# A change to a kernel

A Trainium2 kernel in raw Bass for eight cores. Each change is traced through the code before it is run; then its result is given, and at the end why.

## The inputs

From the reference program:

~~~python
D_MODEL = 1024
BATCH = 8
SEQ = 4096
DEPTH = 1
D_MIX = D_MODEL
D_A = D_MIX // 2
D_B = D_MIX - D_A
N_HEADS_A = 4
HEAD_DIM_A = D_A // N_HEADS_A
CHUNK = 128
POOL_WINDOWS = (2, 4, 8, 16)
N_POOL_GROUPS = len(POOL_WINDOWS)
POOL_GROUP_DIM = D_B // N_POOL_GROUPS
D_FF = 4 * D_MODEL
N_MOD = 6
EPS = 1e-6
def setup_inputs(seed: int = 0) -> dict:
    key = jax.random.key(seed)
    ks = jax.random.split(key, 20)
    f32 = jnp.float32
    nrm = lambda k, shape, scale: jax.random.normal(k, shape, f32) * scale
    return {
        "x": nrm(ks[0], (BATCH, SEQ, D_MODEL), 1.0),
        "c": nrm(ks[1], (BATCH, D_MODEL), 1.0),
        "w_ada": nrm(ks[2], (D_MODEL, N_MOD * D_MODEL), 0.5 * D_MODEL ** -0.5),
        "b_ada": nrm(ks[3], (N_MOD * D_MODEL,), 0.01),
        "norm1_pre": 1.0 + nrm(ks[4], (D_MODEL,), 0.02),
        "norm1_post": 1.0 + nrm(ks[5], (D_MODEL,), 0.02),
        "w_in": nrm(ks[6], (D_MODEL, 2 * D_A + D_B), D_MODEL ** -0.5),
        "w_spatial": nrm(ks[7], (N_HEADS_A, CHUNK, CHUNK), 0.5 * CHUNK ** -0.5),
        "b_spatial": 1.0 + nrm(ks[8], (N_HEADS_A, CHUNK), 0.02),
        "ln_v_gain": 1.0 + nrm(ks[9], (D_A,), 0.02),
        "ln_v_bias": nrm(ks[10], (D_A,), 0.02),
        "w_pool": nrm(ks[11], (N_POOL_GROUPS, POOL_GROUP_DIM, POOL_GROUP_DIM), POOL_GROUP_DIM ** -0.5),
        "b_pool": nrm(ks[12], (N_POOL_GROUPS, POOL_GROUP_DIM), 0.02),
        "pool_scale": 1.0 + nrm(ks[13], (D_B,), 0.02),
        "w_out": nrm(ks[14], (D_MIX, D_MODEL), D_MIX ** -0.5),
        "norm2_pre": 1.0 + nrm(ks[15], (D_MODEL,), 0.02),
        "norm2_post": 1.0 + nrm(ks[16], (D_MODEL,), 0.02),
        "w_fc1": nrm(ks[17], (DEPTH, D_MODEL, D_FF), D_MODEL ** -0.5)[0],
        "w_fc2": nrm(ks[18], (D_FF, D_MODEL), D_FF ** -0.5),
    }
~~~

## The kernel

This version passes the check below. Parts that the changes do not touch are left out, as marked.

~~~python
import contextlib
import numpy as np
import concourse.bass as bass
import concourse.mybir as mybir
from concourse.bass_utils import run_bass_kernel_spmd
F32 = mybir.dt.float32
BF16 = mybir.dt.bfloat16
I32 = mybir.dt.int32
AF = mybir.ActivationFunctionType
ALU = mybir.AluOpType
D = 1024
SEQ = 4096
T = 256
NJ = 32
EPS = 1e-6
C_C, C_N1, C_N2, C_LG, C_LB, C_BP, C_PS, C_RC, C_BA, C_BB = 0, 8, 16, 24, 28, 32, 36, 40, 104, 136
NCV = 40 + 64 + 32 + 4
G1, SH1, G2, SH2 = 32, 0, 40, 16
ADA = (4, 5, 6, 7, 0, 1, 2, 3, 8, 9, 10, 11)
NB = len(ADA)
LATE = (4, 3, 5)
CH_COL = {0: 0, 1: 8, 3: 16, 4: 24}
MB = (6, 7)
FB = (4, 5)
STEADY = {3: 3, 4: 4, 5: 5, 6: 6, 8: 8, 10: 10, 11: 11, 13: 13, 14: 14, 15: 15}
FIRST = {0: 4, 1: 5, 2: 6, 4: 8, 6: 10, 7: 11, 13: 13, 14: 14, 15: 15}
def stage(i, jp):
    return (FIRST if i == 0 else STEADY).get(jp, 0)
class Count:
    def __init__(self, sem):
        self.sem = sem
        self.n = 0
    def up(self, ins):
        self.n += 1
        ins.then_inc(self.sem, 1)
    def wait(self, e):
        e.wait_ge(self.sem, self.n)
SEMS = (
    "l_cv", "l_g1", "l_g2", "l_bt", "l_ws", "l_mk", "l_id", "l_wp", "l_win0", "l_win1", "l_wzT", "l_psb", "l_wout",
    "l_fc1_0", "l_fc1_1", "l_fc1_2", "l_fc1_3",
    "l_wa0", "l_wa1", "l_wa2", "l_wa3", "l_wa4", "l_wa5", "l_wa6", "l_wa7", "l_wa8", "l_wa9", "l_ba0", "l_ba1", "l_x0", "l_x1", "l_x2", "st_x0", "st_x1", "st_x2",
    "f2p0", "f2p1", "f2p2", "f2p3", "f2w0", "f2w1", "f2w2", "f2w3", "f2r0", "f2r1", "f2r2", "f2r3",
    "p_ada", "p_col", "p_red", "p_bt", "p_tr", "p_z", "p_u", "p_v", "p_sp", "p_fold", "p_o", "p_fc1", "p_fc2",
    "a_th", "a_wsp", "a_sq1", "a_sq2", "a_h1", "a_h2", "a_t1", "a_t2", "a_z", "a_u", "a_vg", "a_vq",
    "a_sqm", "a_relu", "a_sqf",
    "d_sc", "d_scb", "d_unit", "d_gb", "d_row", "d_gp", "d_mc", "d_wm", "d_bt", "d_step", "d_r1", "d_r2", "d_h1", "d_h2", "d_t1",
    "d_t2", "d_zc", "d_yb", "d_fold", "d_bb", "d_rm", "d_ssms", "d_ssfs", "d_rf", "d_rv", "d_vn", "d_evs", "d_gm", "d_res", "d_gf", "d_resf",
    "g_init", "g_ya", "g_hid",
)
def build(NT=16):
    S_ = NT * T
    nc = bass.Bass("TRN2", target_bir_lowering=False)
    def dt_in(name, shape):
        return nc.dram_tensor(name, shape, F32, kind="ExternalInput").ap()
    x_d = dt_in("x", [S_, D])
    cvec_d = dt_in("cvec", [128, NCV])
    n1pb_d = dt_in("n1pb", [128, D])
    n2pb_d = dt_in("n2pb", [128, D])
    bspb_d = dt_in("bspb", [128, 512])
    mask_d = dt_in("mask", [128, 512])
    wspT_d = dt_in("wspT", [128, 512])
    ident_d = dt_in("ident", [128, 128])
    wpool_d = dt_in("wpool", [128, 512])
    wzT_d = dt_in("wzT", [128, 4096])
    psb_d = dt_in("psb", [128, 512])
    bada_d = dt_in("bada", [1, 2048])
    wada_d = dt_in("wada", [128, 8 * 3072])
    wadb_d = dt_in("wadb", [128, 8 * 3072])
    win_d = dt_in("w_in", [128, 8 * 1024])
    wout_d = dt_in("w_out", [128, 8 * 1024])
    fc1_d = dt_in("w_fc1", [128, 4 * 8 * 1024])
    fc2_d = dt_in("w_fc2", [4096, D])
    out_d = nc.dram_tensor("out", [S_, D], F32, kind="ExternalOutput").ap()
    fc2s_d = nc.dram_tensor("fc2s", [4096, D], BF16, kind="Internal").ap()
    with contextlib.ExitStack() as st:
        def sb(name, shape, dt):
            return st.enter_context(nc.sbuf_tensor(name, shape, dt))
        w_in_sb = sb("w_in_sb", [128, 8, 1536], BF16)
        w_out_sb = sb("w_out_sb", [128, 8, 1024], BF16)
        fc1_sb = sb("fc1_sb", [128, 4, 8, 1024], BF16)
        fc2buf = sb("fc2buf", [128, 4, 2, 1024], BF16)
        wsp_sb = sb("wsp_sb", [128, 4, 128], BF16)
        wpool_sb = sb("wpool_sb", [128, 4, 128], BF16)
# ... lines 84 to 98 left out
        Z = sb("Z", [128, 4, 272], F32)
# ... lines 100 to 103 left out
        rl = sb("rl", [128, 2, 512], F32)
        hid = sb("hid", [128, 3, 512], BF16)
        ps = st.enter_context(nc.psum_tensor("ps", [128, 8, 512], F32))
        S = {n: st.enter_context(nc.semaphore(n)) for n in SEMS}
        def bank_bf(b):
            return ps[:, b, :].bitcast(BF16)
        def stg4(ti):
            return tmp[:, ti, :] if ti < 2 else vg[:, ti - 2, :]
        def xs(slot, s):
            return xb[:, slot, s * 1024:(s + 1) * 1024]
        top = [0]
        def smcol(n):
            a = top[0]
            top[0] += n
            assert top[0] <= 96
            return a
# ... lines 120 to 137 left out
        def home8(slot):
            if slot >= 8:
                return fc2buf[:, 2 * slot - 16:2 * slot - 14, :, :].rearrange("p a j n -> p (a j n)").bitcast(F32)
            return fc1_flat[:, slot * 4096:(slot + 1) * 4096].bitcast(F32)
        def wa_stage(n):
            return home8(n % 8).rearrange("p (k c) -> p k c", c=256)
        PAIR_HOME = ((4, 5, 6, 7), (0, 1, 2, 3), (8, 9, 2, 3))
        def unit(v, k):
            return home8(PAIR_HOME[v][k // 2])[:, (k % 2) * 1024:(k % 2 + 1) * 1024]
        def home_loads(slot, v, j):
            first = len([n for n in range(NB) if n % 8 == slot])
            return first + len([1 for a in range(3) for b in range(4) if (a, b) <= (v, j) and PAIR_HOME[a][b] == slot])
        def ada_bank(n):
            return (4, 5)[n % 2] if n < 10 else (2, 3)[n % 2]
        def is_gate(n):
            return ADA[n] // 4 == 2
        def rows_upto(n):
            return min(n, 8)
        def fc1_home(c):
            return (c + 2) % 4
        def rows2(dram, i):
            return dram[i * T:(i + 1) * T, :].rearrange("(s p) d -> p s d", p=128)
        def slab_rows(dram, q):
            return dram[q * 256:(q + 1) * 256, :].rearrange("(j p) n -> p j n", p=128)
        def wb_tile(q):
            return 1 + (q + q // 4) % 4
        def from_host(G):
            return G // 16 <= wb_tile(G % 16)
        def writes_back(G):
            return G >= 0 and G // 16 == wb_tile(G % 16)
        def slab_loads(G):
            same = range(G % 4, G + 1, 4)
            first = len([g for g in same if from_host(g)])
            return first, len(same) - first
        def slab_writes(G):
            return len([g for g in range(G % 4, G + 1, 4) if writes_back(g)])
        def slab_free(e, G):
            if G >= 4:
                e.wait_ge(S["p_fc2"], G - 3)
                if writes_back(G - 4):
                    e.wait_ge(S["f2w%d" % (G % 4)], 16 * slab_writes(G - 4))
        def sp_slab(e, G):
            if G >= 16 * NT or from_host(G):
                return
            q = G % 16
            slab_free(e, G)
            e.wait_ge(S["f2w%d" % (q % 4)], 16 * slab_writes(16 * wb_tile(q) + q))
            e.dma_start(out=fc2buf[:, G % 4, :, :], in_=slab_rows(fc2s_d, q)).then_inc(S["f2r%d" % (G % 4)], 16)
        def sp_write_back(e, G):
            if G >= 16 * NT or not writes_back(G):
                return
            e.wait_ge(S["f2p%d" % (G % 4)], 16 * slab_loads(G)[0])
            e.dma_start(out=slab_rows(fc2s_d, G % 16), in_=fc2buf[:, G % 4, :, :]).then_inc(S["f2w%d" % (G % 4)], 16)
        def sp_store(e, i, s):
            e.wait_ge(S["d_resf"], 4 * i + 2 * s + 2)
            at = i * T + s * 128
            e.dma_start(out=out_d[at:at + 128, :], in_=xs(i % 3, s)).then_inc(S["st_x%d" % (i % 3)], 16)
        def sp_x_load(e, i):
            if i >= 3:
                e.wait_ge(S["st_x%d" % (i % 3)], 32 * (i // 3))
            e.dma_start(out=xb[:, i % 3, :].rearrange("p (s d) -> p s d", s=2),
                        in_=rows2(x_d, i)).then_inc(S["l_x%d" % (i % 3)], 16)
        def sp_ada(e, n):
            if n >= 8:
                e.wait_ge(S["p_ada"], n - 7)
            e.dma_start(out=wa_stage(n), in_=wada_v[:, n, :, :]).then_inc(S["l_wa%d" % (n % 8)], 16)
        def sp_late(e, v, j):
            slot = PAIR_HOME[v][j]
            if v < 2:
                e.wait_ge(S["p_ada"], slot + 1 + (8 if v == 1 else 0))
            elif slot == 2:
                e.wait_ge(S["d_unit"], 15)
            elif slot == 3:
                e.wait_ge(S["p_red"], 2)
            e.dma_start(out=home8(slot), in_=wadb_v[:, v, j, :]).then_inc(S["l_wa%d" % slot], 16)
        def sync_program(e):
# ... lines 214 to 252 left out
            for sl in range(min(3, NT)):
                e.wait_ge(S["st_x%d" % sl], 32 * len(range(sl, NT, 3)))
        def pool_slab(e, G):
            if G >= 16 * NT or not from_host(G):
                return
            slab_free(e, G)
            if G < 4:
                e.wait_ge(S["d_unit"], 19 if G < 2 else 21)
            e.dma_start(out=fc2buf[:, G % 4, :, :], in_=slab_rows(fc2_d, G % 16)).then_inc(S["f2p%d" % (G % 4)], 16)
        def pool_fc1(e, c):
            if c % 2 == 0:
                e.wait_ge(S["d_unit"], 5 if c == 0 else 13)
            else:
                e.wait_ge(S["p_red"], c)
            e.dma_start(out=fc1_sb[:, fc1_home(c), :, :].rearrange("p k n -> p (k n)"),
                        in_=fc1_v[:, c, :]).then_inc(S["l_fc1_%d" % c], 16)
        def pool_mix(e, i, m):
            if m == 8:
                for s in range(2):
                    e.wait_ge(S["d_evs"], 2 * i + s + 1)
                    if s == 0:
                        e.wait_ge(S["a_u"], 2 * i + 2)
                        if i > 0:
                            e.wait_ge(S["p_o"], 4 * i)
                    e.tensor_tensor(out=yT[:, 0:4, s * 128:(s + 1) * 128], in0=tmpS[:, s, :, :],
                                    in1=ubf[:, :, s * 128:(s + 1) * 128], op=ALU.mult).then_inc(S["g_ya"], 1)
        def gpsimd_program(e):
# ... lines 280 to 283 left out
            e.dma_start(out=ident[:], in_=ident_d[:, :]).then_inc(S["l_id"], 16)
            e.wait_ge(S["p_ada"], 6)
            for hh in range(2):
                e.dma_start(out=w_in_sb[:, hh * 4:(hh + 1) * 4, 0:1024],
# ... lines 288 to 293 left out
            pool_slab(e, 1)
            for i in range(NT):
                for jp in range(16):
                    n = 16 * i + jp
                    e.wait_ge(S["a_relu"], n + 1)
                    if n >= 3:
                        e.wait_ge(S["p_fc2"], n - 2)
                    e.tensor_tensor(out=hid[:, jp % 3, :], in0=rl[:, jp % 2, :], in1=rl[:, jp % 2, :],
                                    op=ALU.mult).then_inc(S["g_hid"], 1)
                    if jp >= 2:
                        pool_slab(e, n + 2)
                    elif n == 1:
                        pool_slab(e, 2)
                        pool_slab(e, 3)
                        pool_fc1(e, 2)
                    if n == 3:
                        pool_fc1(e, 3)
                    if i + 1 < NT:
                        pool_mix(e, i + 1, stage(i, jp))
                pool_slab(e, 16 * i + 18)
                pool_slab(e, 16 * i + 19)
        def pe_transposes(e, n, act_h, dve_h, act_t, dve_t, i):
            for s in range(2):
                e.wait_ge(S[act_h] if s == 0 else S[dve_h], i + 1)
                if n == 1 and i > 0:
                    e.wait_ge(S["a_t2"] if s == 0 else S["d_t2"], i)
                if n == 2:
                    e.wait_ge(S["d_gm"], 4 * i + 4)
                for k in range(8):
                    ins = e.transpose(out=bank_bf(MB[s])[:, k * 128:(k + 1) * 128],
                                      in_=hbf[:, s, k * 128:(k + 1) * 128], identity=ident[:])
                ins.then_inc(S["p_tr"], 1)
        def pe_mix(e, i, m):
            hT = hP[:, i % 2]
            if m == 4:
                pe_transposes(e, 1, "a_h1", "d_h1", "a_t1", "d_t1", i)
            elif m == 5:
                e.wait_ge(S["a_t1"], i + 1)
                e.wait_ge(S["d_t1"], i + 1)
                for gp_ in range(2):
                    for gg in range(2):
                        g = gp_ * 2 + gg
                        for k in range(8):
                            ins = e.matmul(ps[:, MB[gp_], gg * T:(gg + 1) * T],
                                           lhsT=w_in_sb[:, k, 1024 + g * 128:1024 + (g + 1) * 128],
                                           rhs=hT[:, k, :], start=(k == 0), stop=(k == 7))
                    ins.then_inc(S["p_z"], 1)
            elif m == 6:
                for cp in range(2):
                    e.wait_ge(S["a_z"], 2 * i + cp + 1)
                    for cc in range(2):
                        c = cp * 2 + cc
                        for k in range(8):
                            ins = e.matmul(ps[:, MB[cp], cc * T:(cc + 1) * T], lhsT=w_in_sb[:, k, c * 128:(c + 1) * 128],
                                           rhs=hT[:, k, :], start=(k == 0), stop=(k == 7))
                    ins.then_inc(S["p_u"], 1)
                for s in range(2):
                    e.wait_ge(S["a_u"], 2 * i + s + 1)
                    for k in range(8):
                        ins = e.matmul(ps[:, MB[s], :], lhsT=hT[:, k, s * 128:(s + 1) * 128],
                                       rhs=w_in_sb[:, k, 512:1024], start=(k == 0), stop=(k == 7))
                    ins.then_inc(S["p_v"], 1)
            elif m == 8:
                for s in range(2):
                    e.wait_ge(S["d_vn"], 2 * i + s + 1)
                    e.wait_ge(S["a_vg"], 2 * i + s + 1)
                    for h in range(4):
                        ins = e.matmul(ps[:, MB[s], h * 128:(h + 1) * 128], lhsT=vn[:, s, h * 128:(h + 1) * 128],
                                       rhs=wsp_sb[:, h, :], start=True, stop=True)
                    ins.then_inc(S["p_sp"], 1)
            elif m in (10, 11):
                s = m - 10
                if s == 0:
                    e.wait_ge(S["g_ya"], 2 * i + 2)
                    e.wait_ge(S["d_yb"], 4 * i + 4)
                for hf in range(2):
                    if s == 1:
                        e.wait_ge(S["d_gm"], 4 * i + hf + 1)
                    for k in range(8):
                        ins = e.matmul(ps[:, MB[hf], :], lhsT=yT[:, k, s * 128:(s + 1) * 128],
                                       rhs=w_out_sb[:, k, hf * 512:(hf + 1) * 512], start=(k == 0), stop=(k == 7))
                    ins.then_inc(S["p_o"], 1)
            elif m == 15:
                pe_transposes(e, 2, "a_h2", "d_h2", "a_t2", "d_t2", i)
        def pe_fc2(e, i, jp):
            n = 16 * i + jp
            sl = n % 4
            e.wait_ge(S["g_hid"], n + 1)
            if from_host(n):
                e.wait_ge(S["f2p%d" % sl], 16 * slab_loads(n)[0])
            else:
                e.wait_ge(S["f2r%d" % sl], 16 * slab_loads(n)[1])
            if jp == 0 and i > 0:
                e.wait_ge(S["d_gf"], 4 * i)
            for jj in range(2):
                j = jp * 2 + jj
                for s in range(2):
                    for hf in range(2):
                        ins = e.matmul(ps[:, 2 * s + hf, :], lhsT=hid[:, jp % 3, jj * T + s * 128:jj * T + (s + 1) * 128],
                                       rhs=fc2buf[:, sl, jj, hf * 512:(hf + 1) * 512], start=(j == 0), stop=(j == NJ - 1))
            ins.then_inc(S["p_fc2"], 1)
        def pe_ada(e, n):
            bank = ada_bank(n)
            e.wait_ge(S["l_wa%d" % (n % 8)], 16 * (n // 8 + 1))
            if n >= 10:
                e.wait_ge(S["d_fold"], 32)
            elif n >= 2:
                e.wait_ge(S["d_row"], n - 1)
            if is_gate(n):
                at = (ADA[n] % 4) * 256
                for k in range(8):
                    e.matmul(ps[:, bank, 0:256], lhsT=scb[:, k, :], rhs=wa_stage(n)[:, k, :], start=(k == 0), stop=False)
                e.wait_ge(S["l_ba0"], 16)
                e.matmul(ps[:, bank, 0:256], lhsT=ones[0:1, :], rhs=bada_row[:, at:at + 256],
                         start=False, stop=True).then_inc(S["p_ada"], 1)
                return
            for k in range(8):
                ins = e.matmul(ps[0:1, bank, 0:256], lhsT=scv[:, k:k + 1], rhs=wa_stage(n)[:, k, :],
                               start=(k == 0), stop=(k == 7))
            ins.then_inc(S["p_ada"], 1)
        def pe_ada_col(e, n):
            b = ADA[n]
            row = rows_upto(n)
            e.wait_ge(S["d_row"], row + 1)
            col0 = CH_COL[b // 4] + (b % 4) * 2
            for q in range(2):
                ins = e.matmul(ps[:, 0, col0 + q:col0 + q + 1], lhsT=mrow[0:1, row % 2, q * 128:(q + 1) * 128],
                               rhs=ones[0:1, 0:1], start=True, stop=True)
            ins.then_inc(S["p_col"], 1)
        def pe_late(e, v):
            e.wait_ge(S["d_unit"], 8 * v + 8)
            acc = unit(v, 7)
            if v < 2:
                e.wait_ge(S["d_mc"], 1)
                col0 = CH_COL[LATE[v]]
                for j in range(8):
                    ins = e.matmul(ps[:, 0, col0 + j:col0 + j + 1], lhsT=acc[:, j * 128:(j + 1) * 128], rhs=ones[:, 0:1],
                                   start=True, stop=True)
            else:
                e.wait_ge(S["a_vg"], 4)
                for hf in range(2):
                    ins = e.matmul(ps[:, MB[hf], :], lhsT=ones[:, :], rhs=acc[:, hf * 512:(hf + 1) * 512],
                                   start=True, stop=True)
            ins.then_inc(S["p_red"], 1)
        def pe_fold(e, k):
            if k == 0:
                e.wait_ge(S["l_wzT"], 16)
                e.wait_ge(S["l_wp"], 16)
            if k >= 2:
                e.wait_ge(S["d_fold"], 4 * (k - 1))
            for g in range(4):
                ins = e.matmul(ps[:, 2 + k % 2, g * 128:(g + 1) * 128], lhsT=wzT[:, g, k * 128:(k + 1) * 128],
                               rhs=wpool_sb[:, g, :], start=True, stop=True)
            ins.then_inc(S["p_fold"], 1)
        FOLD_AT = {2: (0, 1, 2, 3), 3: (4, 5), 4: (6, 7)}
        def tensor_program(e):
# ... lines 450 to 457 left out
            e.wait_ge(S["d_wm"], 1)
            e.matmul(ps[:, 1, :], lhsT=ones[:, :], rhs=vg[:, 0, :], start=True, stop=True).then_inc(S["p_bt"], 1)
            pe_ada_col(e, 7)
            e.wait_ge(S["l_id"], 16)
# ... lines 462 to 474 left out
            pe_mix(e, 0, 10)
            pe_mix(e, 0, 11)
            pe_late(e, 0)
            pe_mix(e, 0, 15)
            pe_late(e, 1)
            for i in range(NT):
                h2T = hP[:, i % 2]
                for jp in range(16):
                    n = 16 * i + jp
                    if jp == 0:
                        e.wait_ge(S["a_t2"], i + 1)
                        e.wait_ge(S["d_t2"], i + 1)
                    if n >= 2:
                        e.wait_ge(S["a_relu"], n - 1)
                    elif n == 0:
                        e.wait_ge(S["d_mc"], 4)
                        e.wait_ge(S["d_gp"], 4)
                    if i == 0 and jp % 4 == 0:
                        e.wait_ge(S["l_fc1_%d" % (jp // 4)], 16)
                    for jj in range(2):
                        j = jp * 2 + jj
                        for k in range(8):
                            ins = e.matmul(ps[:, FB[jp % 2], jj * T:(jj + 1) * T], lhsT=fc1_sb[:, fc1_home(jp // 4), k, (j % 8) * 128:(j % 8 + 1) * 128],
                                           rhs=h2T[:, k, :], start=(k == 0), stop=(k == 7))
                    ins.then_inc(S["p_fc1"], 1)
                    if jp >= 2:
                        pe_fc2(e, i, jp - 2)
                    if n == 3:
                        pe_late(e, 2)
                    if n == 4:
                        e.wait_ge(S["d_gp"], 6)
                    if i + 1 < NT:
                        pe_mix(e, i + 1, stage(i, jp))
                pe_fc2(e, i, 14)
                pe_fc2(e, i, 15)
        def act_norm_h(e, i, r_ready, r_ap, done):
            e.wait_ge(S[r_ready], i + 1)
            if done == "a_h2" or i > 0:
                e.wait_ge(S["p_tr"], 4 * i + (2 if done == "a_h2" else 0))
            e.activation(out=hbf[:, 0, :], in_=xs(i % 3, 0), func=AF.Identity, scale=r_ap[:, 0:1]).then_inc(S[done], 1)
        def act_norm_t(e, i, n, gcol, shcol, done):
            e.wait_ge(S["p_tr"], 4 * i + 2 * n - 1)
            for k in range(8):
                ins = e.activation(out=hP[:, i % 2, k, 0:128], in_=bank_bf(MB[0])[:, k * 128:(k + 1) * 128],
                                   func=AF.Identity, scale=mc[:, gcol + k:gcol + k + 1], bias=mc[:, shcol + k:shcol + k + 1])
            ins.then_inc(S[done], 1)
        def act_mix(e, i, m):
            slot = i % 3
            if m == 1:
                e.wait_ge(S["l_x%d" % slot], 16 * (i // 3 + 1))
                for s in range(2):
                    if s == 1:
                        e.wait_ge(S["a_sq1"], 2 * i + 1)
                    e.activation(out=junk[:, 0:2, :].rearrange("p a c -> p (a c)"), in_=xs(slot, s), func=AF.Square,
                                 accum_out=sm[:, c_ss1 + s:c_ss1 + s + 1]).then_inc(S["a_sq1"], 1)
            elif m == 3:
                act_norm_h(e, i, "d_r1", r1, "a_h1")
            elif m == 4:
                act_norm_t(e, i, 1, G1, SH1, "a_t1")
            elif m == 5:
                if i > 0:
                    e.wait_ge(S["d_zc"], i)
                    e.wait_ge(S["d_yb"], 4 * i)
                for gp_ in range(2):
                    e.wait_ge(S["p_z"], 2 * i + gp_ + 1)
                    e.activation(out=Z[:, 2 * gp_:2 * gp_ + 2, 16:272],
                                 in_=ps[:, MB[gp_], :].rearrange("p (g t) -> p g t", g=2),
                                 func=AF.Identity).then_inc(S["a_z"], 1)
            elif m == 6:
                for cp in range(2):
                    e.wait_ge(S["p_u"], 2 * i + cp + 1)
                    if i > 0:
                        e.wait_ge(S["g_ya"], 2 * i)
                    e.activation(out=ubf[:, 2 * cp:2 * cp + 2, :].rearrange("p c t -> p (c t)"), in_=ps[:, MB[cp], :],
                                 func=AF.Gelu_apprx_tanh).then_inc(S["a_u"], 1)
                for s in range(2):
                    e.wait_ge(S["p_v"], 2 * i + s + 1)
                    if i == 0:
                        e.wait_ge(S["a_wsp"], 1)
                        e.wait_ge(S["p_bt"], 1)
                    elif s == 0:
                        e.wait_ge(S["d_res"], 4 * i)
                        if i > 1:
# ... lines 558 to 561 left out
                    e.activation(out=junk[:, 2 + s, :], in_=vg[:, s, :], func=AF.Square,
                                 accum_out=sm[:, c_vq + s:c_vq + s + 1]).then_inc(S["a_vq"], 1)
            elif m in (10, 11):
                s = m - 10
                for hf in range(2):
                    n = 4 * i + 2 * s + hf
                    e.wait_ge(S["p_o"], n + 1)
                    if s == 1 and hf == 0:
                        e.wait_ge(S["d_ssms"], 2 * i + 1)
                    e.activation(out=junk[:, 2 + hf, :], in_=ps[:, MB[hf], :], func=AF.Square,
                                 accum_out=sm[:, c_ssm + hf:c_ssm + hf + 1]).then_inc(S["a_sqm"], 1)
            elif m == 13:
                for s in range(2):
                    e.wait_ge(S["d_res"], 4 * i + 2 * s + 2)
                    if s == 1:
                        e.wait_ge(S["a_sq2"], 2 * i + 1)
                    elif i + 1 < NT:
                        e.wait_ge(S["a_sq1"], 2 * i + 4)
                    e.activation(out=junk[:, 0:2, :].rearrange("p a c -> p (a c)"), in_=xs(slot, s), func=AF.Square,
                                 accum_out=sm[:, c_ss2 + s:c_ss2 + s + 1]).then_inc(S["a_sq2"], 1)
            elif m == 14:
                act_norm_h(e, i, "d_r2", r2, "a_h2")
            elif m == 15:
                act_norm_t(e, i, 2, G2, SH2, "a_t2")
        def scalar_program(e):
            e.wait_ge(S["l_cv"], 16)
            e.activation(out=sm[:, c_th:c_th + 8], in_=cv[:, C_C:C_C + 8], func=AF.Tanh, scale=0.5).then_inc(S["a_th"], 1)
            e.wait_ge(S["g_init"], 2)
            act_mix(e, 0, 1)
            act_mix(e, 0, 3)
            e.wait_ge(S["d_wm"], 1)
            e.activation(out=wsp_sb[:].rearrange("p h t -> p (h t)"), in_=vg[:, 0, :],
                         func=AF.Identity).then_inc(S["a_wsp"], 1)
            e.wait_ge(S["d_mc"], 2)
            act_mix(e, 0, 4)
            act_mix(e, 0, 5)
            act_mix(e, 0, 6)
            act_mix(e, 0, 10)
            act_mix(e, 0, 11)
            act_mix(e, 1, 1)
            act_mix(e, 0, 13)
            act_mix(e, 0, 14)
            e.wait_ge(S["d_mc"], 4)
            act_mix(e, 0, 15)
            act_mix(e, 1, 3)
            for i in range(NT):
                for jp in range(16):
                    n = 16 * i + jp
                    e.wait_ge(S["p_fc1"], n + 1)
                    if n >= 2:
                        e.wait_ge(S["g_hid"], n - 1)
                    e.activation(out=rl[:, jp % 2, :], in_=ps[:, FB[jp % 2], :], func=AF.Relu).then_inc(S["a_relu"], 1)
                    if i + 1 < NT:
                        act_mix(e, i + 1, stage(i, jp))
                    if jp == 12 and i + 2 < NT:
                        act_mix(e, i + 2, 1)
                e.wait_ge(S["p_fc2"], 16 * i + 16)
                if i > 0:
                    e.wait_ge(S["d_ssfs"], i)
                for b_ in range(4):
                    if b_ >= 2:
                        e.wait_ge(S["a_sqf"], 4 * i + b_ - 1)
                    elif i + 1 < NT:
                        e.wait_ge(S["a_sqm"], 4 * (i + 1) + 3 + b_)
                    e.activation(out=junk[:, 2 + b_ % 2, :], in_=ps[:, b_, :], func=AF.Square,
                                 accum_out=sm[:, c_ssf + b_:c_ssf + b_ + 1]).then_inc(S["a_sqf"], 1)
        def dve_rstd(e, step, src, c0, n, inv_d, ready):
            vv, r = sm[:, c0:c0 + n], sm[:, c0 + n:c0 + 2 * n]
            t, u = sm[:, c0 + 2 * n:c0 + 3 * n], sm[:, c0 + 3 * n:c0 + 4 * n]
            step.up(e.tensor_scalar(out=vv, in0=src, scalar1=inv_d, scalar2=EPS, op0=ALU.mult, op1=ALU.add))
            step.wait(e)
            step.up(e.tensor_scalar(out=r.bitcast(I32), in0=vv.bitcast(I32), scalar1=-0.5, scalar2=1597463007.0,
                                    op0=ALU.mult, op1=ALU.add))
            for it in range(2):
                step.wait(e)
                step.up(e.tensor_tensor(out=t, in0=r, in1=r, op=ALU.mult))
                step.wait(e)
                step.up(e.scalar_tensor_tensor(out=u, in0=t, scalar=-0.5, in1=vv, op0=ALU.mult, op1=ALU.mult))
                step.wait(e)
                ins = e.scalar_tensor_tensor(out=r, in0=u, scalar=1.5, in1=r, op0=ALU.add, op1=ALU.mult)
                if it == 0:
                    step.up(ins)
                else:
                    ins.then_inc(S[ready], 1)
        def dve_norm_h(e, i, r_ready, r_ap, done):
            e.wait_ge(S[r_ready], i + 1)
            if done == "d_h2" or i > 0:
                e.wait_ge(S["p_tr"], 4 * i + (2 if done == "d_h2" else 0))
            e.tensor_scalar(out=hbf[:, 1, :], in0=xs(i % 3, 1), scalar1=r_ap[:, 1:2], scalar2=None,
                            op0=ALU.mult).then_inc(S[done], 1)
        def dve_norm_t(e, i, n, gcol, shcol, done):
            e.wait_ge(S["p_tr"], 4 * i + 2 * n)
            for k in range(8):
                ins = e.tensor_scalar(out=hP[:, i % 2, k, 128:256], in0=bank_bf(MB[1])[:, k * 128:(k + 1) * 128],
                                      scalar1=mc[:, gcol + k:gcol + k + 1], scalar2=mc[:, shcol + k:shcol + k + 1],
                                      op0=ALU.mult, op1=ALU.add)
            ins.then_inc(S[done], 1)
        def dve_pooling(e, step, i, g):
# ... lines 660 to 662 left out
            src = Z[:, g, :]
            e.wait_ge(S["a_z"], 2 * i + (1 if g < 2 else 2))
            if g > 0:
                e.wait_ge(S["d_yb"], 4 * i + g)
            for k in range(m):
# ... lines 668 to 671 left out
                if k < m - 1:
                    step.up(e.tensor_tensor(out=dst[:, lo:272], in0=src[:, lo:272], in1=src[:, lo - sh:272 - sh],
                                            op=ALU.add))
                else:
                    step.up(e.scalar_tensor_tensor(out=dst[:, lo:272], in0=src[:, lo:272], scalar=bias,
                                                   in1=src[:, lo - sh:272 - sh], op0=ALU.add, op1=ALU.add))
                src = dst
            step.wait(e)
            if i > 0:
                e.wait_ge(S["p_o"], 4 * i)
            ins = e.scalar_tensor_tensor(out=yT[:, 4 + g, :], in0=Z[:, g, 16:272], scalar=-1.0 * w, in1=src[:, 16:272],
                                         op0=ALU.mult, op1=ALU.add)
# ... lines 684 to 696 left out
        def dve_mix(e, step, i, m):
            slot = i % 3
            if m == 1:
                e.wait_ge(S["a_sq1"], 2 * i + 2)
                dve_rstd(e, step, sm[:, c_ss1:c_ss1 + 2], k_1, 2, 1.0 / D, "d_r1")
            elif m == 3:
                dve_norm_h(e, i, "d_r1", r1, "d_h1")
            elif m == 4:
                dve_norm_t(e, i, 1, G1, SH1, "d_t1")
            elif m == 5:
                if i > 0:
                    e.wait_ge(S["d_yb"], 4 * i)
                    e.tensor_copy(out=Z[:, :, 0:16], in_=Z[:, :, 256:272]).then_inc(S["d_zc"], 1)
                    e.wait_ge(S["d_zc"], i)
            elif m == 6:
                for g in range(4):
                    dve_pooling(e, step, i, g)
# ... lines 714 to 725 left out
                for s in range(2):
                    if i > 0:
                        e.wait_ge(S["p_sp"], 2 * i)
                    e.tensor_scalar(out=vn[:, s, :], in0=vg[:, s, :], scalar1=sm[:, c_mean + s:c_mean + s + 1],
                                    scalar2=rv[:, s:s + 1], op0=ALU.subtract, op1=ALU.mult).then_inc(S["d_vn"], 1)
            elif m == 8:
                for s in range(2):
                    e.wait_ge(S["p_sp"], 2 * i + s + 1)
                    if i > 0:
                        e.wait_ge(S["g_ya"], 2 * i + s - 1)
# ... lines 736 to 739 left out
                    ins.then_inc(S["d_evs"], 1)
            elif m in (10, 11):
                s = m - 10
                for hf in range(2):
                    ti = 2 * s + hf
                    e.wait_ge(S["a_sqm"], 4 * i + ti + 1)
                    if ti == 0 and i > 0:
                        e.wait_ge(S["d_res"], 4 * i)
                        if i > 1:
# ... lines 749 to 773 left out
        def dve_ada(e, n):
            e.wait_ge(S["p_ada"], n + 1)
            if is_gate(n):
                cols = slice((ADA[n] % 4) * 256, (ADA[n] % 4) * 256 + 256)
                e.wait_ge(S["l_g1"], 16)
                e.tensor_tensor(out=gp1[:, cols], in0=ps[:, ada_bank(n), 0:256], in1=gp1[:, cols],
                                op=ALU.mult).then_inc(S["d_gp"], 1)
                return
            row = rows_upto(n)
            if row >= 2:
                e.wait_ge(S["p_col"], row - 1)
            e.tensor_copy(out=mrow[0:1, row % 2, :], in_=ps[0:1, ada_bank(n), 0:256]).then_inc(S["d_row"], 1)
        def dve_late(e, v, ks):
            for k in ks:
# ... lines 788 to 793 left out
                e.wait_ge(S["d_unit"], 8 * v + k)
                if v == 2 and k == 1:
                    e.wait_ge(S["d_gb"], 1)
                e.scalar_tensor_tensor(out=unit(v, k), in0=unit(v, k), scalar=scv[:, k:k + 1],
                                       in1=unit(v, k - 1), op0=ALU.mult, op1=ALU.add).then_inc(S["d_unit"], 1)
        def dve_gate2_bias(e):
            e.wait_ge(S["l_ba1"], 16)
            e.wait_ge(S["d_unit"], 17)
            e.tensor_tensor(out=unit(2, 0)[0:1, :], in0=unit(2, 0)[0:1, :], in1=bada_row2, op=ALU.add).then_inc(S["d_gb"], 1)
        def dve_gate2(e):
            e.wait_ge(S["l_g2"], 16)
            e.wait_ge(S["p_red"], 3)
            for hf in range(2):
                cols = slice(hf * 512, (hf + 1) * 512)
                e.tensor_tensor(out=gp2[:, cols], in0=ps[:, MB[hf], :], in1=gp2[:, cols], op=ALU.mult).then_inc(S["d_gp"], 1)
        def dve_fold(e, k):
            if k == 0:
                e.wait_ge(S["l_psb"], 16)
            e.wait_ge(S["p_fold"], k + 1)
            for g in range(4):
                e.scalar_tensor_tensor(out=w_in_sb[:, k, 1024 + g * 128:1024 + (g + 1) * 128],
                                       in0=ps[:, 2 + k % 2, g * 128:(g + 1) * 128], scalar=1.0 / (2 << g),
                                       in1=tmpS[:, 0, g, :], op0=ALU.mult, op1=ALU.mult).then_inc(S["d_fold"], 1)
        def dve_modulation(e, half):
            a = 16 * half
            nrm = C_N1 if half == 0 else C_N2
            e.wait_ge(S["p_col"] if half == 0 else S["p_red"], 8 if half == 0 else 2)
            e.tensor_tensor(out=mc[:, a:a + 16], in0=ps[:, 0, a:a + 16], in1=cv[:, C_BA + a:C_BA + a + 16],
                            op=ALU.add).then_inc(S["d_mc"], 1)
            e.wait_ge(S["d_mc"], 2 * half + 1)
            e.scalar_tensor_tensor(out=mc[:, 32 + 8 * half:40 + 8 * half], in0=mc[:, a + 8:a + 16], scalar=1.0,
                                   in1=cv[:, nrm:nrm + 8], op0=ALU.add, op1=ALU.mult).then_inc(S["d_mc"], 1)
        def vector_program(e):
# ... lines 827 to 851 left out
            dve_mix(e, step, 0, 4)
            e.wait_ge(S["p_bt"], 1)
            e.wait_ge(S["l_bt"], 16)
            e.tensor_tensor(out=cv[:, C_BB:C_BB + 4], in0=cv[:, C_BP:C_BP + 4], in1=cv[:, C_PS:C_PS + 4],
# ... lines 856 to 861 left out
            e.wait_ge(S["d_bt"], 1)
            e.wait_ge(S["d_bb"], 1)
            e.wait_ge(S["d_fold"], 32)
            dve_mix(e, step, 0, 6)
            for n in range(8, 11):
                dve_ada(e, n)
            dve_mix(e, step, 0, 8)
            dve_ada(e, 11)
            e.wait_ge(S["d_gp"], 4)
            dve_mix(e, step, 0, 10)
            dve_mix(e, step, 0, 11)
            dve_late(e, 0, range(8))
            dve_mix(e, step, 1, 1)
            dve_mix(e, step, 0, 13)
            dve_mix(e, step, 0, 14)
            dve_late(e, 1, range(8))
            dve_modulation(e, 1)
            e.wait_ge(S["d_mc"], 4)
            dve_mix(e, step, 0, 15)
            dve_mix(e, step, 1, 3)
            dve_late(e, 2, range(1))
            dve_gate2_bias(e)
            dve_late(e, 2, range(1, 4))
            for i in range(NT):
                for jp in range(16):
                    if i + 1 < NT:
                        dve_mix(e, step, i + 1, stage(i, jp))
                    if i == 0 and jp == 1:
                        dve_late(e, 2, range(4, 8))
                    if i == 0 and jp == 3:
                        dve_gate2(e)
                    if jp == 14 and i + 2 < NT:
                        dve_mix(e, step, i + 2, 1)
                for b_ in range(4):
                    e.wait_ge(S["a_sqf"], 4 * i + b_ + 1)
                    if b_ == 0 and i == 0:
                        e.wait_ge(S["d_gp"], 6)
                    if b_ == 0:
                        e.wait_ge(S["d_res"], 4 * min(i + 2, NT))
                        if i > 0:
                            e.wait_ge(S["d_resf"], 4 * i)
                    hf = b_ % 2
                    e.tensor_tensor(out=stg4(b_), in0=ps[:, b_, :], in1=gp2[:, hf * 512:(hf + 1) * 512],
                                    op=ALU.mult).then_inc(S["d_gf"], 1)
                ssf = sm[:, c_ssf:c_ssf + 4].rearrange("p (s h) -> p s h", h=2)
                e.tensor_tensor(out=sm[:, c_ssfs:c_ssfs + 2], in0=ssf[:, :, 0], in1=ssf[:, :, 1],
                                op=ALU.add).then_inc(S["d_ssfs"], 1)
                e.wait_ge(S["d_ssfs"], i + 1)
                dve_rstd(e, step, sm[:, c_ssfs:c_ssfs + 2], k_f, 2, 1.0 / D, "d_rf")
                e.wait_ge(S["d_rf"], i + 1)
                for b_ in range(4):
                    s, hf = divmod(b_, 2)
                    xh = xs(i % 3, s)[:, hf * 512:(hf + 1) * 512]
                    e.wait_ge(S["d_gf"], 4 * i + b_ + 1)
                    e.scalar_tensor_tensor(out=xh, in0=stg4(b_), scalar=rf[:, s:s + 1], in1=xh,
                                           op0=ALU.mult, op1=ALU.add).then_inc(S["d_resf"], 1)
        with nc.Block() as block:
            @block.tensor
            def _(e):
                tensor_program(e)
            @block.scalar
            def _(e):
                scalar_program(e)
            @block.vector
            def _(e):
                vector_program(e)
            @block.gpsimd
            def _(e):
                gpsimd_program(e)
            @block.sync
            def _(e):
                sync_program(e)
    return nc
def _host_inputs(inputs, NT=16):
    f = lambda a: np.ascontiguousarray(np.asarray(a, dtype=np.float32))
    S = NT * T
    x = f(inputs["x"])
    c = f(inputs["c"])
    pmaj = lambda w: np.ascontiguousarray(f(w).reshape(8, 128, -1).transpose(1, 0, 2).reshape(128, -1))
    col = lambda v, n: np.ascontiguousarray(f(v).reshape(n, 128).T)
    rc = np.zeros((4, 16), np.float32)
    for g in range(4):
        w = 2 << g
        for t in range(16):
            rc[g, t] = w / min(t + 1, w)
    shared = {
        "n1pb": np.ascontiguousarray(np.broadcast_to(f(inputs["norm1_post"])[None, :], (128, D))),
        "n2pb": np.ascontiguousarray(np.broadcast_to(f(inputs["norm2_post"])[None, :], (128, D))),
        "bspb": np.ascontiguousarray(np.broadcast_to(f(inputs["b_spatial"]).reshape(1, 512), (128, 512))),
        "mask": np.ascontiguousarray(np.tile(np.triu(np.ones((128, 128), np.float32)), (1, 4))),
# ... lines 952 to 982 left out
def kernel(**inputs):
    in_maps = _host_inputs(inputs, 16)
    nc = build(16)
    res = run_bass_kernel_spmd(nc, in_maps, core_ids=list(range(len(in_maps))))
    return np.stack([np.asarray(r["out"], dtype=np.float32) for r in res.results], axis=0)
~~~

## The check

Each version is built for the chip and then run in the instruction-level simulator with its race detector on. The run must end, and the outputs must be finite and agree with the reference within bounds. A version can fail by a data race, a semaphore race, a deadlock, NaN or inf, wrong values, a read of memory that it has not written, or a refusal by the build. The simulator fills memory that was never written with NaN and refuses most reads of bytes that still belong to an earlier tile. The race detector takes semaphore waits and drains, with what follows from them, as order. Queue order serves between TensorE's matmuls and transposes, except in the row-tile case below; on another engine it does not order a compute instruction's write after an earlier compute instruction's read, whatever the distance. It also counts as data races, when nothing orders them, two engines on one PSUM bank and 32-partition quadrant, reads included; two matmuls from different row tiles of one tiling mode into one bank and quadrant; and two Pool instructions in which different Q7 cores both read or both write the same 16 partitions, the cores being counted from each operand's start partition. A wait on an engine's compute instruction covers its earlier compute instructions. Most reads of SBUF or PSUM bytes last written under another tensor's name are refused, padding included.

## Change 1, to the kernel above

~~~diff
--- before.py
+++ after.py
@@ -40,7 +40,7 @@
     "l_fc1_0", "l_fc1_1", "l_fc1_2", "l_fc1_3",
     "l_wa0", "l_wa1", "l_wa2", "l_wa3", "l_wa4", "l_wa5", "l_wa6", "l_wa7", "l_wa8", "l_wa9", "l_ba0", "l_ba1", "l_x0", "l_x1", "l_x2", "st_x0", "st_x1", "st_x2",
     "f2p0", "f2p1", "f2p2", "f2p3", "f2w0", "f2w1", "f2w2", "f2w3", "f2r0", "f2r1", "f2r2", "f2r3",
-    "p_ada", "p_col", "p_red", "p_bt", "p_tr", "p_z", "p_u", "p_v", "p_sp", "p_fold", "p_o", "p_fc1", "p_fc2",
+    "p_ada", "p_col", "p_red", "p_bt", "p_tr", "p_z", "p_u", "p_v", "p_sp", "p_fold", "p_o", "p_fc1", "p_fc2", "p_last",
     "a_th", "a_wsp", "a_sq1", "a_sq2", "a_h1", "a_h2", "a_t1", "a_t2", "a_z", "a_u", "a_vg", "a_vq",
     "a_sqm", "a_relu", "a_sqf",
     "d_sc", "d_scb", "d_unit", "d_gb", "d_row", "d_gp", "d_mc", "d_wm", "d_bt", "d_step", "d_r1", "d_r2", "d_h1", "d_h2", "d_t1",
@@ -392,6 +392,23 @@
                         ins = e.matmul(ps[:, 2 * s + hf, :], lhsT=hid[:, jp % 3, jj * T + s * 128:jj * T + (s + 1) * 128],
                                        rhs=fc2buf[:, sl, jj, hf * 512:(hf + 1) * 512], start=(j == 0), stop=(j == NJ - 1))
             ins.then_inc(S["p_fc2"], 1)
+        def pe_last_fc2(e):
+            for s in range(2):
+                for jp in (14, 15):
+                    n = 16 * (NT - 1) + jp
+                    sl = n % 4
+                    if s == 0:
+                        e.wait_ge(S["g_hid"], n + 1)
+                        e.wait_ge(S["f2r%d" % sl], 16 * slab_loads(n)[1])
+                    for jj in range(2):
+                        for hf in range(2):
+                            ins = e.matmul(ps[:, 2 * s + hf, :], lhsT=hid[:, jp % 3, jj * T + s * 128:jj * T + (s + 1) * 128],
+                                           rhs=fc2buf[:, sl, jj, hf * 512:(hf + 1) * 512], start=False,
+                                           stop=(jp == 15 and jj == 1))
+                    if s == 1:
+                        ins.then_inc(S["p_fc2"], 1)
+                if s == 0:
+                    ins.then_inc(S["p_last"], 1)
         def pe_ada(e, n):
             bank = ada_bank(n)
             e.wait_ge(S["l_wa%d" % (n % 8)], 16 * (n // 8 + 1))
@@ -505,8 +522,10 @@
                         e.wait_ge(S["d_gp"], 6)
                     if i + 1 < NT:
                         pe_mix(e, i + 1, stage(i, jp))
-                pe_fc2(e, i, 14)
-                pe_fc2(e, i, 15)
+                if i + 1 < NT:
+                    pe_fc2(e, i, 14)
+                    pe_fc2(e, i, 15)
+            pe_last_fc2(e)
         def act_norm_h(e, i, r_ready, r_ap, done):
             e.wait_ge(S[r_ready], i + 1)
             if done == "a_h2" or i > 0:
@@ -615,11 +634,18 @@
                         act_mix(e, i + 1, stage(i, jp))
                     if jp == 12 and i + 2 < NT:
                         act_mix(e, i + 2, 1)
-                e.wait_ge(S["p_fc2"], 16 * i + 16)
+                if i + 1 < NT:
+                    e.wait_ge(S["p_fc2"], 16 * i + 16)
+                else:
+                    e.wait_ge(S["p_last"], 1)
                 if i > 0:
                     e.wait_ge(S["d_ssfs"], i)
                 for b_ in range(4):
                     if b_ >= 2:
+                        if i + 1 == NT:
+                            e.wait_ge(S["p_fc2"], 16 * NT)
+                            if b_ == 3:
+                                e.wait_ge(S["d_gf"], 4 * i + 3)
                         e.wait_ge(S["a_sqf"], 4 * i + b_ - 1)
                     elif i + 1 < NT:
                         e.wait_ge(S["a_sqm"], 4 * (i + 1) + 3 + b_)
@@ -892,8 +918,11 @@
                         dve_gate2(e)
                     if jp == 14 and i + 2 < NT:
                         dve_mix(e, step, i + 2, 1)
-                for b_ in range(4):
-                    e.wait_ge(S["a_sqf"], 4 * i + b_ + 1)
+                for b_ in (0, 1, 2, 3) if i + 1 < NT else (0, 1, 3, 2):
+                    if i + 1 == NT and b_ == 3:
+                        e.wait_ge(S["p_fc2"], 16 * NT)
+                    else:
+                        e.wait_ge(S["a_sqf"], 4 * i + b_ + 1)
                     if b_ == 0 and i == 0:
                         e.wait_ge(S["d_gp"], 6)
                     if b_ == 0:
@@ -903,6 +932,7 @@
                     hf = b_ % 2
                     e.tensor_tensor(out=stg4(b_), in0=ps[:, b_, :], in1=gp2[:, hf * 512:(hf + 1) * 512],
                                     op=ALU.mult).then_inc(S["d_gf"], 1)
+                e.wait_ge(S["a_sqf"], 4 * i + 4)
                 ssf = sm[:, c_ssf:c_ssf + 4].rearrange("p (s h) -> p s h", h=2)
                 e.tensor_tensor(out=sm[:, c_ssfs:c_ssfs + 2], in0=ssf[:, :, 0], in1=ssf[:, :, 1],
                                 op=ALU.add).then_inc(S["d_ssfs"], 1)
@@ -912,7 +942,7 @@
                 for b_ in range(4):
                     s, hf = divmod(b_, 2)
                     xh = xs(i % 3, s)[:, hf * 512:(hf + 1) * 512]
-                    e.wait_ge(S["d_gf"], 4 * i + b_ + 1)
+                    e.wait_ge(S["d_gf"], 4 * i + (b_ + 1 if i + 1 < NT else 4))
                     e.scalar_tensor_tensor(out=xh, in0=stg4(b_), scalar=rf[:, s:s + 1], in1=xh,
                                            op0=ALU.mult, op1=ALU.add).then_inc(S["d_resf"], 1)
         with nc.Block() as block:
~~~

### Trace

1. Hunks in the diff's order.
 - SEMS gains `p_last`.
 - New `pe_last_fc2` issues tile 15's last two second-layer steps, with loop order s, jp, jj, hf. It touches PSUM banks 0 to 3, `hid`, `fc2buf`, and semaphores `g_hid`, `f2r*`, `p_fc2`, `p_last`.
 - `tensor_program` skips `pe_fc2(e, i, 14)` and `pe_fc2(e, i, 15)` for the last tile and calls `pe_last_fc2` after the loop.
 - ScalarE's tail waits on `p_last` for the last tile, adds `p_fc2` at b_ 2 and 3, and `d_gf` at b_ 3.
 - VectorE's gate product runs in order 0, 1, 3, 2 on the last tile, with b_ 3 waiting on `p_fc2`.
 - A new `a_sqf` wait precedes the `ssf` sum in every tile.
 - The final residual waits for `d_gf` of 4*i+4 on the last tile.

2. Semaphore name and Python. `S` is built from SEMS, so `p_last` exists. The list holds somewhat over a hundred names, far from the 256 in the Trainium skill's overview. `for b_ in (0, 1, 2, 3) if i + 1 < NT else (0, 1, 3, 2)` parses as a conditional iterable. `pe_last_fc2` uses NT, `slab_loads`, `hid` and `fc2buf`, all in scope.

3. Indices in `pe_last_fc2`, NT = 16. For jp 14, n = 254, sl = 2, hid slot 14 % 3 = 2. For jp 15, n = 255, sl = 3, hid slot 0. Is the `f2r` family the right one? `from_host(254)` asks 15 <= wb_tile(14), and wb_tile lies in 1..4, so it is false; the same holds for 255. The branch without a host case is right. Waits are g_hid >= 255 then 256, and the full f2r counts of slots 2 and 3, all taken during s = 0. The s = 1 matmuls follow on the same engine, so those waits precede them too.

4. Arithmetic. For bank 0 (s 0, hf 0) the order is jp14 jj0, jp14 jj1, jp15 jj0, jp15 jj1, that is j = 28, 29, 30, 31, as in `pe_fc2`. `start=False` is right, since j = 0 was issued at jp 0 with `start=(j == 0)`, and each bank holds one group. No other matmul enters banks 0 to 3 meanwhile: with i = 15 `pe_mix` is not called, and FB is banks 4 and 5. `stop` falls on j = 31. Values agree.

5. Could the later p_fc2 increments starve someone? In the last tile the loop calls pe_fc2 for jp up to 13, so p_fc2 reaches 254 before `pe_last_fc2`. GpSimd at n = 255 waits for p_fc2 >= 253, met. `slab_free` asks G - 3, at most 252 for G = 255, met. GpSimd's a_relu 256 needs ScalarE's relu of n = 255, which needs p_fc1 256 and g_hid 254; PE issued that fc1 before. So g_hid 256 arrives without anything from `pe_last_fc2`. Increments on the s = 1 half of jp 14 and jp 15 bring p_fc2 to 255 and 256, each after both halves of the slab's use. The left-out part of `sync_program` cannot be checked for other waits; the printed helpers ask no more than 252.

6. What does p_last cover? `ins` at the end of s = 0 is jp 15, jj 1, hf 1, bank 1. The tensor-engine page of the Trainium skill says matmuls start and complete in program order, and a wait covers earlier instructions, so banks 0 and 1 are both complete. PE then writes only banks 2 and 3. ScalarE b_ 0 and 1 read banks 0 and 1: no shared bank with PE.

7. ScalarE and VectorE on the last tile, base 4*i = 60.
 - ScalarE: b0 after p_last 1, d_ssfs 15, giving a_sqf 61; b1 gives 62; b2 after p_fc2 256 and a_sqf 61, giving 63; b3 after p_fc2 256, d_gf 63, a_sqf 62, giving 64.
 - VectorE: b0 after a_sqf 61 gives d_gf 61; b1 after a_sqf 62 gives 62; b3 after p_fc2 256 gives 63; b2 after a_sqf 63 gives 64.

 Bank 0: ScalarE, then VectorE by a_sqf 61. Bank 1: the same by 62. Bank 2: ScalarE b2, then VectorE by a_sqf 63. Bank 3: VectorE first, then ScalarE by d_gf 63. Is 63 truly b3's increment? It is the third product in the order 0, 1, 3, 2, and d_gf stood at 60, so yes. All four banks are ordered, as the PSUM page of the skill demands even for reads against reads.

8. Cycle? ScalarE b3 needs VectorE b3, which needs p_fc2 256 and VectorE b1, which needs ScalarE b1. VectorE b2 needs ScalarE b2, which needs PE and ScalarE b0. ScalarE b2 waits on nothing from VectorE's tail. PE waits on neither in `pe_last_fc2`. No cycle.

9. Buffers written early. VectorE b3 writes `stg4(3)`, which is vg[:, 1, :]. It no longer waits for a_sqf 64; can an earlier ScalarE access of vg be open? ScalarE's vg square sits in mix 6 of tile 15, run during tile 14, and VectorE has already passed a_sqf 61, which covers it. VectorE's own earlier reads of vg and tmp are covered by d_res >= 64 and d_resf >= 60 at b_ 0. `stg4(2)` written after `stg4(3)` is a different row.

10. ScalarE's junk and sums. b2 reuses junk row 2 after a_sqf 61 (b0), b3 reuses row 3 after 62 (b1). b0 and b1 reuse rows last written by tile 14's b2 and b3; d_ssfs 15 follows VectorE's a_sqf 60, so these are ordered. The accumulator columns c_ssf were read by the d_ssfs 15 instruction, also waited.

11. The `ssf` sum. With b2 the last product, VectorE has only a_sqf 63 there; b3's column would be open. The new `e.wait_ge(S["a_sqf"], 4 * i + 4)` closes that with 64. On tiles 0 to 14 the count was already reached by b_ 3, so it adds nothing.

12. Residual loop. On the last tile count 62 or 63 would not name the right b_ after the swap, but the wait is d_gf >= 64 for every b_, covering all four `stg4` rows. For earlier tiles the expression is 4*i + b_ + 1 with the old order. d_resf order is unchanged, so `sp_store` with 4*i + 2*s + 2 still means half s.

13. Semaphore ownership: p_last and p_fc2 are raised by PE only, a_sqf by ScalarE, d_gf by VectorE, each in queue order; no wait can be met by another increment. The middle trip, i = 7, takes the old branch in each hunk.

14. Weighing. No fault found. The riskiest new access is VectorE's read of bank 3 ahead of ScalarE's; `e.wait_ge(S["d_gf"], 4 * i + 3)` orders it, and the `a_sqf` wait before the sum repairs the order that the swap would lose. The left-out lines carry little that the change touches. The forecast is a pass.

Verdict before the run: it passes the check (chance of passing: 95 in 100).

### Result

The version passed the check. It also gave the right result on a Trainium2 chip.

## Why change 1 passed

A near version failed with a data race:

~~~text
PsumBankConflict: PSUM bank conflict (core 0): DVE READ(ps) and the earlier Activation READ(ps) both use PSUM bank 0, partitions 0-31, and nothing orders them: the earlier instruction is Activation instruction #863 and engine DVE is only synchronized with Activation instructions through #862.
Prior Instruction I-11978 : ACT Activation out=[dt.bfloat16@junk_set+1024:[[2048, 128], [1, 512]], dt.float32@sm_set+41:[[96, 128], [1, 1]]] in=[dt.float32@ps_set:[[4096, 128], [1, 512]], 0, 1, 0] func=ActivationFunctionType.Square  update:S[a_sqf]++1
[cut]
~~~

From that version to this one:

~~~diff
--- before.py
+++ after.py
@@ -645,4 +645,6 @@
                         if i + 1 == NT:
                             e.wait_ge(S["p_fc2"], 16 * NT)
+                            if b_ == 3:
+                                e.wait_ge(S["d_gf"], 4 * i + 3)
                         e.wait_ge(S["a_sqf"], 4 * i + b_ - 1)
                     elif i + 1 < NT:
@@ -917,11 +919,9 @@
                     if jp == 14 and i + 2 < NT:
                         dve_mix(e, step, i + 2, 1)
-                for b_ in range(4):
-                    if i + 1 < NT:
+                for b_ in (0, 1, 2, 3) if i + 1 < NT else (0, 1, 3, 2):
+                    if i + 1 == NT and b_ == 3:
+                        e.wait_ge(S["p_fc2"], 16 * NT)
+                    else:
                         e.wait_ge(S["a_sqf"], 4 * i + b_ + 1)
-                    elif b_ < 2:
-                        e.wait_ge(S["p_last"], 1)
-                    else:
-                        e.wait_ge(S["p_fc2"], 16 * NT)
                     if b_ == 0 and i == 0:
                         e.wait_ge(S["d_gp"], 6)
@@ -943,5 +943,5 @@
                     s, hf = divmod(b_, 2)
                     xh = xs(i % 3, s)[:, hf * 512:(hf + 1) * 512]
-                    e.wait_ge(S["d_gf"], 4 * i + b_ + 1)
+                    e.wait_ge(S["d_gf"], 4 * i + (b_ + 1 if i + 1 < NT else 4))
                     e.scalar_tensor_tensor(out=xh, in0=stg4(b_), scalar=rf[:, s:s + 1], in1=xh,
                                            op0=ALU.mult, op1=ALU.add).then_inc(S["d_resf"], 1)
~~~

ScalarE squares banks 0 to 3 and VectorE multiplies the same banks by `gp2`. The Trainium skill's PSUM page makes two engines on one bank and quadrant a collision, two reads included, and the check counts it so.

The near version let VectorE start bank 0 and 1 after `e.wait_ge(S["p_last"], 1)` and bank 2 and 3 after `e.wait_ge(S["p_fc2"], 16 * NT)`. Those order it after the matmuls, not after ScalarE's squares. Its message names a VectorE read and Activation #863 on bank 0. That instruction's output at `junk_set+1024` is junk row 2, and it updates `a_sqf`: the `b_ = 0` square.

Here VectorE waits for `a_sqf` 61, 62 and 63 before banks 0, 1 and 2. Only bank 3 is taken by VectorE first, on `p_fc2` 256, and there the order runs the other way: `e.wait_ge(S["d_gf"], 4 * i + 3)` holds ScalarE to `d_gf` 63. The order 0, 1, 3, 2 makes bank 3's product the third increment after 60, so 63 names it. Without that wait bank 3 would likely be the same kind of conflict (not run). The wait for `a_sqf` 64 before the `ssf` sum covers ScalarE's last square.

No cycle forms: ScalarE's `b_ = 2` square does not wait for any product of this tile.

The trace in hindsight. The forecast was right. Step 7 decided it, by ordering both readers on each of the four banks; step 8 shows that the reversed order on bank 3 closes no cycle.

Step 12 is false in "count 62 or 63 would not name the right b_": 62 still marks bank 1's product; 63 moved to bank 3's, and 64 to bank 2's. The wait for 64 covers all four either way.

Step 13 is false in "takes the old branch in each hunk": the `a_sqf` wait before the sum has no condition, so at i = 7 it runs with 32, already reached by `b_ = 3`, as step 11 says.

Step 5 left the unprinted part of `sync_program` open; the pass shows no deadlock there in the simulator, and the chip run was right too.

To carry over. When a consumer of PSUM banks is released earlier by the matmul's semaphore, check each bank for a second reading engine and find the wait that orders the two readers. If the order of increments is changed, recount which operation each awaited value names.
